# A change to a kernel

A Trainium2 kernel in Tile for eight cores. Each change is traced through the code before it is run; then its result is given, and at the end why.

## The inputs

From the reference program:

~~~python
D_MODEL = 1024
BATCH = 1
SEQ = 256
DEPTH = 2
D_MIX = D_MODEL
CONV_DIM = D_MIX // 4
CONV_K = 3
MLA_HEADS = 8
MLA_NOPE = 64
MLA_ROPE = 32
MLA_V = 64
MLA_Q_RANK = 384
MLA_KV_RANK = 256
LRU_DIM = D_MIX // 4
LRU_BLOCKS = 4
LRU_BW = LRU_DIM // LRU_BLOCKS
LRU_CONV_K = 4
LRU_C = 8.0
ROPE_THETA = 10000.0
Q_BLOCK = 128
D_FF = 3584
N_EXPERTS = 8
TOP_K = 2
N_DENSE = (DEPTH + 1) // 2
N_MOE = DEPTH // 2
DN_ALPHA = (2.0 * DEPTH) ** 0.25
DN_BETA = (8.0 * DEPTH) ** -0.25
LN_EPS = 1e-5
RMS_EPS = 1e-6
IN_SPLITS = (CONV_DIM, CONV_DIM, CONV_DIM, MLA_Q_RANK, MLA_KV_RANK, MLA_ROPE, LRU_DIM, LRU_DIM)
D_IN = sum(IN_SPLITS)
MIX_SPLITS = (CONV_DIM, MLA_HEADS * MLA_V, LRU_DIM)
kernel_name = "hymba_style_conv_mla_rglru_moe_encoder"
~~~

The reference program's inputs, by name, type and shape, before any split over the cores:

~~~text
x: bfloat16 [1, 256, 1024]
ln_in_g: bfloat16 [1024]
ln_in_b: bfloat16 [1024]
w_in: bfloat16 [2, 1024, 1952]
conv_w: bfloat16 [2, 3, 256]
q_norm_g: bfloat16 [2, 384]
w_uq: bfloat16 [2, 384, 768]
kv_norm_g: bfloat16 [2, 256]
w_ukv: bfloat16 [2, 256, 1024]
lru_conv_w: bfloat16 [2, 4, 256]
lru_conv_b: bfloat16 [2, 256]
lru_wa: bfloat16 [2, 2, 4, 64, 64]
lru_ba: bfloat16 [2, 2, 256]
lru_wi: bfloat16 [2, 2, 4, 64, 64]
lru_bi: bfloat16 [2, 2, 256]
lru_lam: bfloat16 [2, 2, 256]
mix_norm_g: bfloat16 [2, 1024]
w_out: bfloat16 [2, 1024, 1024]
ln1_g: bfloat16 [2, 1024]
ln1_b: bfloat16 [2, 1024]
dense_w_gate: bfloat16 [1, 1024, 3584]
dense_w_up: bfloat16 [1, 1024, 3584]
dense_w_down: bfloat16 [1, 3584, 1024]
moe_w_router: bfloat16 [1, 1024, 8]
moe_w_gate: bfloat16 [1, 8, 1024, 3584]
moe_w_up: bfloat16 [1, 8, 1024, 3584]
moe_w_down: bfloat16 [1, 8, 3584, 1024]
ln2_g: bfloat16 [2, 1024]
ln2_b: bfloat16 [2, 1024]
~~~

## The kernel

This version passes the check below. Parts that the changes do not touch are left out, as marked.

~~~python
import numpy as np
from concourse import bass, mybir
F32 = mybir.dt.float32
F16 = mybir.dt.float16
BF16 = mybir.dt.bfloat16
I32 = mybir.dt.int32
ALU = mybir.AluOpType
AF = mybir.ActivationFunctionType
AX = mybir.AxisListType
GROUPS = [list(range(8))]
ALL8 = ("core_a", "core_b", "hbm")
ALPHA = float((2.0 * 2) ** 0.25)
SCALE = float(96 ** -0.5)
def input_shard_spec():
    return {
        "x": (None, ALL8, None),
        "conv_w": (None, None, ALL8),
        "w_uq": (None, None, ALL8),
        "w_ukv": (None, None, ALL8),
        "lru_wa": (None, None, ("core_a", "core_b"), None, "hbm"),
        "lru_wi": (None, None, ("core_a", "core_b"), None, "hbm"),
        "lru_ba": (None, None, ALL8),
# ... lines 23 to 53 left out
def kernel(tc, ins, outs):
    nc = tc.nc
    V, S, G, T, Q = nc.vector, nc.scalar, nc.gpsimd, nc.tensor, nc.sync
    out = outs[0]
    cnp, hnp = _consts()
    cdr = nc.inline_tensor(cnp, "k_const_f32")
    hdr = nc.inline_tensor(hnp, "k_const_f16")
    pid = Q.partition_id()
    own32 = pid * 32
    oth32 = (pid // 2) * 64 + (32 - (pid % 2) * 32)
    def sync_dep(a, b):
        tc.add_manual_dep(
            a.ins, b.ins.name,
            mybir.DependencyInfo(mybir.DependencyClass.Sync, mybir.DependencyReason.DATA),
            reason="pacing",
        )
    from contextlib import ExitStack
    with ExitStack() as es:
        wp = es.enter_context(tc.sbuf_pool(name="wp", bufs=1))
        cp = es.enter_context(tc.sbuf_pool(name="cp", bufs=1))
        bk = es.enter_context(tc.sbuf_pool(name="bk", bufs=1))
        pp = es.enter_context(tc.psum_pool(name="pp", bufs=8))
        def ps(dt=F32, n=512):
            return pp.tile([128, n], dt, name="psb", tag="psb")
        mxs = ExitStack()
        wk = mxs.enter_context(tc.sbuf_pool(name="mx", bufs=1))
        xin = cp.tile([32, 1024], BF16, name="xin")
        S.dma_start(out=xin[:], in_=ins["x"][0])
        cf = cp.tile([128, 640], F32, name="cf")
        rope = wk.tile([128, 512], F32, name="rope")
        ch = cp.tile([128, 192], F16, name="ch")
        S.dma_start(out=ch[:], in_=hdr[:, :])
        S.dma_start(out=cf[:, 0:640], in_=cdr[:, 0:640])
        S.dma_start(out=rope[64:96, :], in_=cdr[64:96, 640:1152])
        pr = cp.tile([128, 128], BF16, name="pr")
        G.memset(pr[:], 0.0)
        def r128(ap):
            return ap.rearrange("(k c) -> k c", c=128)
        S.dma_start(out=pr[0:8, :], in_=r128(ins["ln_in_g"][:]))
        S.dma_start(out=pr[8:16, :], in_=r128(ins["ln_in_b"][:]))
        for i, nm in enumerate(("ln1_g", "ln1_b", "ln2_g", "ln2_b")):
            S.dma_start(out=pr[16 + 16 * i:32 + 16 * i, :], in_=ins[nm][:, :].rearrange("l (k c) -> (l k) c", c=128))
        S.dma_start(out=pr[80:86, :], in_=ins["q_norm_g"][:, :].rearrange("l (k c) -> (l k) c", c=128))
        S.dma_start(out=pr[86:90, :], in_=ins["kv_norm_g"][:, :].rearrange("l (k c) -> (l k) c", c=128))
        for l in range(2):
            mg = ins["mix_norm_g"][l]
            rows = pr[90 + 8 * l:98 + 8 * l, :]
            S.dma_start(out=rows[:, 0:64], in_=mg[256:768].rearrange("(r c) -> r c", c=64))
            S.dma_start(out=rows[:, 64:96], in_=mg[0:256].rearrange("(r c) -> r c", c=32))
            S.dma_start(out=rows[:, 96:128], in_=mg[768:1024].rearrange("(r c) -> r c", c=32))
        pr2 = cp.tile([32, 128], BF16, name="pr2")
        G.memset(pr2[:], 0.0)
        lcw = ins["lru_conv_w"][:, :, :].rearrange("l k c -> (l k) c")
        for j, o in enumerate((own32, own32, oth32)):
            Q.dma_start(out=pr2[0:8, 32 * j:32 * j + 32], in_=lcw[:, bass.ds(o, 32)])
            Q.dma_start(out=pr2[8:10, 32 * j:32 * j + 32], in_=ins["lru_conv_b"][:, bass.ds(o, 32)])
        for j, nm in enumerate(("lru_ba", "lru_bi", "lru_lam")):
            S.dma_start(out=pr2[10 + 2 * j:12 + 2 * j, 0:64], in_=ins[nm][:, :, :].rearrange("l d c -> l (d c)"))
        S.dma_start(out=pr2[16:22, 64:96], in_=ins["conv_w"][:, :, :].rearrange("l k c -> (l k) c"))
        W = [dict() for _ in range(2)]
        def load_mixer(l):
            w = W[l]
            win = ins["w_in"][l].rearrange("(k p) c -> p k c", p=128)
            w["lat"] = []
            for i in range(2):
                t = wp.tile([128, 4, 672], BF16, name="lat%d_%d" % (l, i), tag="D%d" % (3 + i))
                Q.dma_start(out=t[:], in_=win[:, 4 * i:4 * i + 4, 768:1440])
                w["lat"].append(t)
            w["z"] = wk.tile([128, 8, 224], BF16, name="z%d" % l)
            for j, o in enumerate((own32 + 256, own32, own32 + 512, own32 + 1440, own32 + 1696, own32 + 1696, oth32 + 1696)):
                Q.dma_start(out=w["z"][:, :, 32 * j:32 * j + 32], in_=win[:, :, bass.ds(o, 32)])
            w["uq"] = wk.tile([128, 3, 128], BF16, name="uq%d" % l)
            uq = ins["w_uq"][l].rearrange("(k p) c -> p k c", p=128)
            Q.dma_start(out=w["uq"][:, :, 0:96], in_=uq)
            Q.dma_start(out=w["uq"][:, :, 96:112], in_=uq[:, :, 80:96])
            Q.dma_start(out=w["uq"][:, :, 112:128], in_=uq[:, :, 64:80])
            w["ukv"] = wk.tile([128, 2, 128], BF16, name="ukv%d" % l)
            Q.dma_start(out=w["ukv"][:], in_=ins["w_ukv"][l].rearrange("(k p) c -> p k c", p=128))
            hb = (pid % 2) * 32
            for nm in ("lru_wa", "lru_wi"):
                t = wk.tile([96, 2, 32], BF16, name=nm + str(l))
                w[nm] = t
                G.memset(t[:], 0.0)
                src = ins[nm][l, :, 0].rearrange("d r c -> r d c")
                Q.dma_start(out=t[0:32], in_=src[bass.ds(hb, 32)])
                Q.dma_start(out=t[64:96], in_=src[bass.ds(32 - hb, 32)])
        def load_wout(l):
            wo = ins["w_out"][l]
            W[l]["out"] = []
            for i in range(2):
                t = wp.tile([128, 4, 1024], BF16, name="wout%d_%d" % (l, i), tag="D%d" % (5 + i))
                W[l]["out"].append(t)
                Q.dma_start(out=t[0:64], in_=wo[256 + 256 * i:512 + 256 * i].rearrange("(r p) d -> p r d", p=64))
                Q.dma_start(out=t[64:96], in_=wo[128 * i:128 * i + 128].rearrange("(r p) d -> p r d", p=32))
                Q.dma_start(out=t[96:128], in_=wo[768 + 128 * i:896 + 128 * i].rearrange("(r p) d -> p r d", p=32))
        load_mixer(0)
        load_wout(0)
        gsrc = ins["moe_w_gate"][0, 0].rearrange("(k p) c -> p k c", p=128)
        usrc = ins["moe_w_up"][0, 0].rearrange("(k p) c -> p k c", p=128)
        dsrc = ins["moe_w_down"][0, 0].rearrange("(j p) c -> p j c", p=128)
        dg = wp.tile([128, 8, 448], BF16, name="dg", tag="D0")
        du = wp.tile([128, 8, 448], BF16, name="du", tag="D1")
        dd = wp.tile([112, 4, 1024], BF16, name="dd", tag="D2")
        Q.dma_start(out=dg[:], in_=ins["dense_w_gate"][0].rearrange("(k p) c -> p k c", p=128))
        Q.dma_start(out=du[:], in_=ins["dense_w_up"][0].rearrange("(k p) c -> p k c", p=128))
        ddl = Q.dma_start(out=dd[:], in_=ins["dense_w_down"][0].rearrange("(k p) c -> p k c", p=112))
        load_mixer(1)
        hist = [ddl]
        def paced(out_ap, in_ap, lag=3):
            d = Q.dma_start(out=out_ap, in_=in_ap)
            if len(hist) >= lag:
                sync_dep(d, hist[-lag])
            hist.append(d)
            return d
        mg_t, mu_t = [], []
        def load_gate_up(pool, j):
            for ts, src, nm in ((mg_t, gsrc, "mg"), (mu_t, usrc, "mu")):
                t = pool.tile([128, 8, 512], BF16, name="%s%d" % (nm, j))
                ts.append(t)
                for hf in range(2):
                    paced(t[:, 4 * hf:4 * hf + 4, :], src[:, 4 * hf:4 * hf + 4, 512 * j:512 * j + 512])
        for j in range(5):
            load_gate_up(wp, j)
        identh = ch[:, 0:128]
        identb = cp.tile([128, 128], BF16, name="identb")
        V.tensor_copy(identb[:], identh)
        pt_ps = ps(BF16, 1024)
        T.transpose(pt_ps[0:128, 0:128], pr[:], identb[:])
        pt = cp.tile([128, 128], F32, name="pt")
        V.tensor_copy(pt[:], pt_ps[:, 0:128])
        pt2_ps = ps(BF16, 1024)
        T.transpose(pt2_ps[0:128, 0:32], pr2[:], identb[0:32, 0:32])
        pt2 = cp.tile([128, 32], F32, name="pt2")
        V.tensor_copy(pt2[:], pt2_ps[:, 0:32])
        epsb = cp.tile([128, 3], F32, name="epsb")
        for i, v in enumerate((1e-5, 1e-6, 1e-18)):
            G.memset(epsb[:, i:i + 1], v)
        LN_EPS, RMS_EPS, TINY = (epsb[:, i:i + 1] for i in range(3))
        table = {"ins": None}
        def order(a, b):
            tc.add_manual_dep(
                a.ins, b.ins.name,
                mybir.DependencyInfo(mybir.DependencyClass.NoSync, mybir.DependencyReason.DATA),
                reason="activation table order",
            )
        def use_table(name, after=()):
            p = S.preload_act_table_set(name)
            for a in after:
                order(p, a)
            if table["ins"] is not None:
                order(p, table["ins"])
            table["ins"] = p
        def act(*a, **k):
            i = S.activation(*a, **k)
            if table["ins"] is not None:
                order(i, table["ins"])
            return i
        def power(dst, src, eps, p, scale=1.0):
            act(dst, src, AF.Ln, bias=eps, scale=scale)
            return act(dst, dst, AF.Exp, scale=p)
        LNT, TANHT = "natural_log_exp_and_others", "exp_and_others"
        use_table(LNT)
        ones_d, ones1, gmask, iota, tri = (cf[:, 128 * i:128 * i + 128] for i in range(5))
        cosT, sinT = rope[64:96, 0:256], rope[64:96, 256:512]
        lam = pt2[0:64, 14:16]
        sp = cp.tile([64, 8], F32, name="sp")
        nl, e, w1, d1, ln, mk = (cp.tile([64, 2], F32, name="sp%d" % i) for i in range(6))
        S.activation(nl[:], lam, AF.Abs)
        act(e[:], nl[:], AF.Exp, scale=-1.0)
        V.tensor_scalar(out=w1[:], in0=e[:], scalar1=1.0, scalar2=None, op0=ALU.add)
        V.tensor_scalar(out=d1[:], in0=w1[:], scalar1=1.0, scalar2=None, op0=ALU.subtract)
        V.tensor_scalar(out=mk[:], in0=d1[:], scalar1=0.0, scalar2=None, op0=ALU.is_equal)
        act(ln[:], w1[:], AF.Ln)
        V.tensor_add(ln[:], ln[:], mk[:])
        V.tensor_add(d1[:], d1[:], mk[:])
        V.reciprocal(d1[:], d1[:])
        V.tensor_mul(ln[:], ln[:], d1[:])
        V.tensor_mul(ln[:], ln[:], e[:])
        V.tensor_scalar(out=nl[:], in0=lam, scalar1=-1.0, scalar2=0.0, op0=ALU.mult, op1=ALU.max)
        V.tensor_add(ln[:], ln[:], nl[:])
        V.tensor_scalar(out=sp[:, 0:2], in0=ln[:], scalar1=2.0, scalar2=None, op0=ALU.mult)
        V.tensor_scalar(out=sp[:, 2:6], in0=pt2[0:64, 10:14], scalar1=0.5, scalar2=None, op0=ALU.mult)
        xall = cp.tile([128, 8, 256], F16, name="xall", tag="ex0")
        lall = wk.tile([128, 8, 384], F16, name="lall")
        yall = wk.tile([128, 8, 32], F32, name="yall")
        def xchg(dst, src, stream, **kw):
            with tc.collective(replica_groups=GROUPS, shared_outs=[dst[:]], sems=1, stream=stream) as cc:
                inc = cc.remote_dma_broadcast_einops(dst[:], src[:], remote_sem=cc.sems[0], **kw)
                cc.wait_inc(cc.sems[0], inc, acquire=[dst[:]])
        def bc(ap, shape, axis):
            return ap.unsqueeze(axis).to_broadcast(shape)
        def layer_norm(r, gi, bi, nm, then=None):
            st = bk.tile([128, 2, 32], F32, name="ln_st")
            sq = bk.tile([128, 8, 32], F32, name="ln_sq")
            S.activation(sq[:], r[:], AF.Square)
            V.tensor_reduce(out=st[:, 0, :], in_=r[:].rearrange("p k t -> p t k"), axis=AX.X, op=ALU.add)
            V.tensor_reduce(out=st[:, 1, :], in_=sq[:].rearrange("p k t -> p t k"), axis=AX.X, op=ALU.add)
            p_ = ps()
            T.matmul(p_[:, 0:64], ones_d, st[:].rearrange("p a t -> p (a t)"), start=True, stop=True)
            mv = bk.tile([128, 2, 32], F32, name="ln_mv")
            V.tensor_copy(mv[:].rearrange("p a t -> p (a t)"), p_[:, 0:64])
            m2 = bk.tile([128, 32], F32, name="ln_m2")
            V.tensor_mul(m2[:], mv[:, 0, :], mv[:, 0, :])
            V.scalar_tensor_tensor(out=m2[:], in0=mv[:, 1, :], scalar=0.0, in1=m2[:], op0=ALU.add, op1=ALU.subtract)
            rs = bk.tile([128, 32], F32, name="ln_rs")
            last = power(rs[:], m2[:], LN_EPS, -0.5)
            if then:
                use_table(then, [last])
            c = bk.tile([128, 8, 32], F32, name="ln_c")
            sh = [128, 8, 32]
            V.tensor_tensor(c[:], r[:], bc(mv[:, 0, :], sh, 1), ALU.subtract)
            V.tensor_tensor(c[:], c[:], bc(pt[:, gi:gi + 8], sh, 2), ALU.mult)
            V.tensor_tensor(c[:], c[:], bc(rs[:], sh, 1), ALU.mult)
            xo = bk.tile([128, 8, 32], F32, name="x_" + nm, tag="xres", bufs=2)
            V.tensor_tensor(xo[:], c[:], bc(pt[:, bi:bi + 8], sh, 2), ALU.add)
            return xo
        def mixer(l, x):
            w = W[l]
            xh = bk.tile([128, 8, 32], F16, name="xh")
            xl = wk.tile([128, 8, 32], F16, name="xl")
# ... lines 274 to 284 left out
            st = wk.tile([128, 2, 32], F32, name="lat_st")
            sq = wk.tile([128, 5, 32], F32, name="lat_sq", tag="P")
# ... lines 287 to 293 left out
            rs = wk.tile([128, 2, 32], F32, name="lat_rs")
            use_table(TANHT, [power(rs[:].rearrange("p a t -> p (a t)"), p_[:, 0:64], RMS_EPS, -0.5)])
            ln_ = wk.tile([128, 6, 32], F32, name="lat_n", tag="PT")
# ... lines 297 to 304 left out
            lw = wk.tile([128, 2, 6, 32], F16, name="lw", tag="kvc")
# ... lines 306 to 310 left out
            for k in range(8):
                T.matmul(zA[:, 0:256], w["z"][:, k, 0:128], xall[:, :, 32 * k:32 * k + 32], start=(k == 0), stop=(k == 7))
            for k in range(8):
                T.matmul(zB[0:96, 0:256], w["z"][:, k, 128:224], xall[:, :, 32 * k:32 * k + 32], start=(k == 0), stop=(k == 7))
            Y = wk.tile([128, 256], F32, name="Y")
            t1, t2, t3, t4, t5, t6 = (wk.tile([128, 260], F32, name="mt%d" % i) for i in range(6))
            A, B, cb, tc_ = t1, t2[:, 0:256], t3[:, 0:256], t4[:, 0:256]
            xp = wk.tile([96, 260], F32, name="xp")
# ... lines 319 to 321 left out
            S.copy(B[64:96, :], zA[0:32, 0:256])
            V.tensor_tensor(A[64:96, 1:257], zA[64:96, 0:256], B[64:96, :], ALU.mult)
            S.copy(cb[64:96, :], zA[32:64, 0:256])
            xc = wk.tile([96, 256], F32, name="xc")
# ... lines 326 to 328 left out
            xc16 = wk.tile([96, 256], F16, name="xc16")
# ... lines 330 to 352 left out
            uu = wk.tile([64, 256], F32, name="uu")
# ... lines 354 to 371 left out
            for k in range(3):
                for pl in range(2):
                    T.matmul(qk[0:96, 0:256], w["uq"][:, k, 0:96], lv[:, :, pl, k, :], start=(n == 0), stop=(n == 5))
# ... lines 375 to 389 left out
            kvc = wk.tile([128, 2, 8, 32], F16, name="kvc", tag="kvc")
# ... lines 391 to 395 left out
            QK = wk.tile([96, 2, 256], F32, name="QK", tag="QK")
# ... lines 397 to 399 left out
            rt = wk.tile([96, 2, 256], F32, name="rt", tag="rt")
# ... lines 401 to 403 left out
            vs = wk.tile([128, 2, 64], F16, name="vs")
# ... lines 405 to 408 left out
            mx = wk.tile([128, 2], F32, name="mx")
            V.tensor_reduce(out=mx[:], in_=sc[:].rearrange("p (b k) -> p b k", b=2), axis=AX.X, op=ALU.max)
            V.tensor_scalar(out=mx[:], in0=mx[:], scalar1=-SCALE, scalar2=None, op0=ALU.mult)
            P = wk.tile([128, 2, 256], F16, name="P", tag="P")
            sm = wk.tile([128, 2], F32, name="sm")
# ... lines 414 to 416 left out
            dgm = wk.tile([128, 2, 128], F16, name="dgm")
# ... lines 418 to 423 left out
            PT = wk.tile([128, 2, 256], F16, name="PT", tag="PT")
# ... lines 425 to 431 left out
            ysq = wk.tile([128, 8, 32], F32, name="ysq", tag="QK")
            yg = wk.tile([128, 8, 32], F32, name="yg", tag="rt")
            V.tensor_mul(ysq[:], yall[:], yall[:])
            G.tensor_tensor(yg[:], yall[:], bc(pt[:, 90 + 8 * l:98 + 8 * l], [128, 8, 32], 2), ALU.mult)
            ys = wk.tile([128, 32], F32, name="ys")
# ... lines 437 to 439 left out
            yv = wk.tile([128, 32], F32, name="yv")
            power(yv[:], p_[:, 0:32], RMS_EPS, -0.5)
            yn = wk.tile([128, 8, 32], F16, name="yn")
# ... lines 443 to 447 left out
            res = bk.tile([128, 8, 32], F32, name="res")
            V.scalar_tensor_tensor(out=res[:].rearrange("p k t -> p (k t)"), in0=x[:].rearrange("p k t -> p (k t)"), scalar=ALPHA, in1=op[:, 0:256], op0=ALU.mult, op1=ALU.add)
            return layer_norm(res, 16 + 8 * l, 32 + 8 * l, "a%d" % l, then=TANHT)
        def reduce_scatter(pt16, x):
            fall = cp.tile([128, 8, 256], F16, name="fall", tag="ex1")
            with tc.collective(replica_groups=GROUPS, shared_outs=[fall[:]], sems=1, stream="f") as cc:
                inc = cc.remote_dma_broadcast_einops(
                    fall[:].rearrange("p r (b t) -> p r b t", b=8), pt16[:], remote_sem=cc.sems[0], rearrange="R p b (S t) -> S p R b t")
                cc.wait_inc(cc.sems[0], inc, acquire=[fall[:]])
            p_ = ps()
            for r in range(8):
                T.matmul(p_[:, 0:256], identh, fall[:, r, :], start=(r == 0), stop=(r == 7))
            res = bk.tile([128, 8, 32], F32, name="res")
            V.scalar_tensor_tensor(out=res[:].rearrange("p k t -> p (k t)"), in0=x[:].rearrange("p k t -> p (k t)"), scalar=ALPHA, in1=p_[:, 0:256], op0=ALU.mult, op1=ALU.add)
            return res
        def silu_mul(dst, g, u, tmp):
            i = act(tmp, g, AF.Tanh, scale=0.5)
            V.scalar_tensor_tensor(out=tmp, in0=tmp, scalar=1.0, in1=g, op0=ALU.add, op1=ALU.mult)
            V.scalar_tensor_tensor(out=dst, in0=tmp, scalar=0.5, in1=u, op0=ALU.mult, op1=ALU.mult)
            return i
        md = {}
        def load_down(i):
            md[i] = wp.tile([128, 4, 1024], BF16, name="md%d" % i, tag="D%d" % i)
            paced(md[i][:], dsrc[:, 4 * i:4 * i + 4, :])
        x0 = wk.tile([128, 8, 32], F32, name="x0", tag="rt")
        xp_ = ps(BF16, 1024)
        for k in range(8):
            T.transpose(xp_[:, 32 * k:32 * k + 32], xin[:, 128 * k:128 * k + 128], identb[0:32, 0:32])
        V.tensor_copy(x0[:].rearrange("p k t -> p (k t)"), xp_[:, 0:256])
        x = layer_norm(x0, 0, 8, "in")
        x = mixer(0, x)
        load_wout(1)
        for i in range(3):
            pass
        xh = bk.tile([128, 8, 32], F16, name="xh")
        V.tensor_copy(xh[:], x[:])
        xchg(xall, xh[:].rearrange("p k t -> p (k t)"), "x", repeat="R p f -> S p R f")
        hT = bk.tile([112, 4, 256], F16, name="hT", tag="xt")
        for c in range(4):
            gu = ps()
            for o, wt in ((0, dg), (256, du)):
                for k in range(8):
                    T.matmul(gu[0:112, o:o + 256], wt[:, k, 112 * c:112 * c + 112], xall[:, :, 32 * k:32 * k + 32], start=(k == 0), stop=(k == 7))
            tmp = bk.tile([128, 256], F32, name="ftmp", tag="ftmp", bufs=2)
            last = silu_mul(hT[:, c], gu[0:112, 0:256], gu[0:112, 256:512], tmp[0:112])
        use_table(LNT, [last])
        part = bk.tile([128, 8, 256], F16, name="part")
# ... lines 495 to 501 left out
        x = layer_norm(reduce_scatter(part, x), 48, 64, "b0")
        for i in range(3):
            load_down(i)
        x = mixer(1, x)
        mxs.close()
        wk = lk = es.enter_context(tc.sbuf_pool(name="lk", bufs=1, reuse_waits="tile"))
        for j in (5, 6):
            load_gate_up(lk, j)
        for i in range(3, 7):
            load_down(i)
        xh = bk.tile([128, 8, 32], F16, name="xh")
# ... lines 513 to 516 left out
        xt = bk.tile([32, 1024], F16, name="xt", tag="xt")
        S.copy(xt[:], tp[0:32, :])
        xg = cp.tile([128, 2, 1024], F16, name="xg", tag="ex0")
        xchg(xg, xt, "x", repeat="R (a h) c -> S (R a) h c", sizes=dict(h=2))
        wr = cp.tile([128, 8, 8], BF16, name="wr")
        S.dma_start(out=wr[:], in_=ins["moe_w_router"][0].rearrange("(k p) e -> p k e", p=128))
        wrf = cp.tile([128, 8, 8], F32, name="wrf")
# ... lines 524 to 527 left out
        lg = wk.tile([32, 8], F32, name="lg")
        V.tensor_copy(lg[:], rp[0:32, 0:8])
        m8 = wk.tile([32, 8], F32, name="m8")
        V.max(m8[:], lg[:])
        nm1 = wk.tile([32, 2], F32, name="nm1")
        V.tensor_scalar(out=nm1[:, 0:1], in0=m8[:, 0:1], scalar1=-1.0, scalar2=None, op0=ALU.mult)
        ee = wk.tile([32, 16], F32, name="ee")
# ... lines 535 to 538 left out
        V.tensor_scalar(out=lg[:], in0=lg[:], scalar1=m8[:, 1:2], scalar2=nm1[:, 1:2], op0=ALU.is_ge, op1=ALU.mult)
        gates = wk.tile([32, 8], F32, name="gates")
        V.tensor_mul(gates[:], lg[:], ee[:, 0:8])
        C = cp.tile([128, 2], F32, name="C")
        xchg(C, gates, "g", rearrange="R (a h) S -> S (R a) h", sizes=dict(h=2))
        M = wk.tile([128, 2], F32, name="M")
        V.tensor_scalar(out=M[:], in0=C[:], scalar1=0.0, scalar2=None, op0=ALU.is_gt)
# ... lines 546 to 548 left out
        slot = wk.tile([128, 8], F32, name="slot")
# ... lines 550 to 552 left out
        V.tensor_scalar(out=slot[:, 2:4], in0=slot[:, 0:2], scalar1=128.0, scalar2=None, op0=ALU.subtract)
        cnt = wk.tile([128, 1], I32, name="cnt")
        V.tensor_add(cnt[:], slot[:, 6:7], slot[:, 7:8])
        pout = bk.tile([128, 8, 256], F16, name="part")
        def experts(first):
            so = 0 if first else 2
            s01 = wk.tile([128, 2, 128], F16, name="s01")
            sg = wk.tile([128, 2, 128], F16, name="sg")
            for h in range(2):
                V.tensor_scalar(out=s01[:, h], in0=iota, scalar1=slot[:, so + h:so + h + 1], scalar2=M[:, h:h + 1], op0=ALU.is_equal, op1=ALU.mult)
                V.tensor_scalar(out=sg[:, h], in0=iota, scalar1=slot[:, so + h:so + h + 1], scalar2=C[:, h:h + 1], op0=ALU.is_equal, op1=ALU.mult)
            xe = wk.tile([128, 8, 128], F16, name="xe")
            for q in range(2):
                gp = ps()
                for i in range(4):
                    b = 4 * q + i
                    for h in range(2):
                        T.matmul(gp[:, 128 * i:128 * i + 128], xg[:, h, 128 * b:128 * b + 128], s01[:, h], start=(h == 0), stop=(h == 1))
                (V.tensor_copy if q else S.copy)(xe[:, 4 * q:4 * q + 4].rearrange("p a s -> p (a s)"), gp[:])
            gtp = ps(F16, 1024)
            for h in range(2):
                T.transpose(gtp[:, 128 * h:128 * h + 128], sg[:, h], identh)
            GT = wk.tile([128, 2, 128], F16, name="GT")
            V.tensor_copy(GT[:].rearrange("p h t -> p (h t)"), gtp[:, 0:256])
            hts = (cp.tile([128, 16, 128], F16, name="hta", tag="ex1"), wk.tile([128, 12, 128], F16, name="htb"))
            for j2 in range(14):
                gu = ps()
                for o, wt in ((0, mg_t), (256, mu_t)):
                    for i in range(2):
                        j = 2 * j2 + i
                        for k in range(8):
                            T.matmul(gu[:, o + 128 * i:o + 128 * i + 128], wt[j // 4][:, k, 128 * (j % 4):128 * (j % 4) + 128], xe[:, k], start=(k == 0), stop=(k == 7))
                tmp = bk.tile([128, 256], F32, name="ftmp", tag="ftmp", bufs=2)
                silu_mul(hts[j2 // 8][:, 2 * (j2 % 8):2 * (j2 % 8) + 2].rearrange("p a s -> p (a s)"), gu[:, 0:256], gu[:, 256:512], tmp[:])
            d0, d1_ = ps(), ps()
            for j in range(28):
                for o, dp in ((0, d0), (512, d1_)):
                    T.matmul(dp[:], hts[j // 16][:, j % 16], md[j // 4][:, j % 4, o:o + 512], start=(j == 0), stop=(j == 27))
            fe = wk.tile([128, 1024], F16, name="fe")
            S.copy(fe[:, 0:512], d0[:])
            V.tensor_copy(fe[:, 512:1024], d1_[:])
            for b2 in range(4):
                dp = ps()
                for i in range(2):
                    b = 2 * b2 + i
                    T.matmul(dp[:, 256 * i:256 * i + 256], fe[:, 128 * b:128 * b + 128], GT[:].rearrange("s h t -> s t h"), start=True, stop=True)
                dst = pout[:, 2 * b2:2 * b2 + 2].rearrange("p a t -> p (a t)")
                if first:
                    (V.tensor_copy if b2 % 2 else S.copy)(dst, dp[:])
                else:
                    V.tensor_add(dst, dst, dp[:])
# ... lines 604 to 609 left out
        x = layer_norm(reduce_scatter(pout, x), 56, 72, "b1")
        xb = wk.tile([128, 8, 32], BF16, name="xb")
# ... lines 612 to 615 left out
        ob = bk.tile([32, 1024], BF16, name="ob", tag="xt")
        S.copy(ob[:, 0:512], tp[0:32, 0:512])
        V.tensor_copy(ob[:, 512:1024], tp[0:32, 512:1024])
        of = cp.tile([128, 2, 1024], BF16, name="of", tag="ex0")
        xchg(of, ob, "o", repeat="R (a h) c -> S (R a) h c", sizes=dict(h=2))
        Q.dma_start(out=out[0].rearrange("(p h) d -> p h d", h=2), in_=of[:])
~~~

## The check

Each version is built for the chip and then run in the instruction-level simulator with its race detector on. The run must end, and the outputs must be finite and agree with the reference within bounds. A version can fail by a data race, a semaphore race, a deadlock, NaN or inf, wrong values, a read of memory that it has not written, or a refusal by the build. The simulator fills memory that was never written with NaN and refuses most reads of bytes that still belong to an earlier tile. Tile gives a tile its slot at its first write; tiles of one tag take their slots in the order in which the code first writes them, while other ready work may be reordered; a deadlock over slots is found when the kernel is built. The race detector takes semaphore waits and drains, with what follows from them, as order. Queue order serves between TensorE's matmuls and transposes, except in the row-tile case below; on another engine it does not order a compute instruction's write after an earlier compute instruction's read, whatever the distance. It also counts as data races, when nothing orders them, two engines on one PSUM bank and 32-partition quadrant, reads included; two matmuls from different row tiles of one tiling mode into one bank and quadrant; and two Pool instructions in which different Q7 cores both read or both write the same 16 partitions, the cores being counted from each operand's start partition. A wait on an engine's compute instruction covers its earlier compute instructions. Most reads of SBUF or PSUM bytes last written under another tensor's name are refused, padding included.

## Change 1, to the kernel above

~~~diff
--- before.py
+++ after.py
@@ -79,112 +79,124 @@
         wk = mxs.enter_context(tc.sbuf_pool(name="mx", bufs=1))
         xin = cp.tile([32, 1024], BF16, name="xin")
         S.dma_start(out=xin[:], in_=ins["x"][0])
-        cf = cp.tile([128, 640], F32, name="cf")
-        rope = wk.tile([128, 512], F32, name="rope")
         ch = cp.tile([128, 192], F16, name="ch")
         S.dma_start(out=ch[:], in_=hdr[:, :])
-        S.dma_start(out=cf[:, 0:640], in_=cdr[:, 0:640])
-        S.dma_start(out=rope[64:96, :], in_=cdr[64:96, 640:1152])
-        pr = cp.tile([128, 128], BF16, name="pr")
-        G.memset(pr[:], 0.0)
+        pr0 = cp.tile([16, 128], BF16, name="pr0")
         def r128(ap):
             return ap.rearrange("(k c) -> k c", c=128)
-        S.dma_start(out=pr[0:8, :], in_=r128(ins["ln_in_g"][:]))
-        S.dma_start(out=pr[8:16, :], in_=r128(ins["ln_in_b"][:]))
-        for i, nm in enumerate(("ln1_g", "ln1_b", "ln2_g", "ln2_b")):
-            S.dma_start(out=pr[16 + 16 * i:32 + 16 * i, :], in_=ins[nm][:, :].rearrange("l (k c) -> (l k) c", c=128))
-        S.dma_start(out=pr[80:86, :], in_=ins["q_norm_g"][:, :].rearrange("l (k c) -> (l k) c", c=128))
-        S.dma_start(out=pr[86:90, :], in_=ins["kv_norm_g"][:, :].rearrange("l (k c) -> (l k) c", c=128))
-        for l in range(2):
-            mg = ins["mix_norm_g"][l]
-            rows = pr[90 + 8 * l:98 + 8 * l, :]
-            S.dma_start(out=rows[:, 0:64], in_=mg[256:768].rearrange("(r c) -> r c", c=64))
-            S.dma_start(out=rows[:, 64:96], in_=mg[0:256].rearrange("(r c) -> r c", c=32))
-            S.dma_start(out=rows[:, 96:128], in_=mg[768:1024].rearrange("(r c) -> r c", c=32))
+        S.dma_start(out=pr0[0:8, :], in_=r128(ins["ln_in_g"][:]))
+        S.dma_start(out=pr0[8:16, :], in_=r128(ins["ln_in_b"][:]))
+        cones = cp.tile([128, 128], F32, name="cones")
+        S.dma_start(out=cones[:], in_=cdr[:, 0:128])
+        cf = cp.tile([128, 512], F32, name="cf")
+        rope = wk.tile([128, 512], F32, name="rope")
+        pr = cp.tile([128, 128], BF16, name="pr")
         pr2 = cp.tile([32, 128], BF16, name="pr2")
-        G.memset(pr2[:], 0.0)
-        lcw = ins["lru_conv_w"][:, :, :].rearrange("l k c -> (l k) c")
-        for j, o in enumerate((own32, own32, oth32)):
-            Q.dma_start(out=pr2[0:8, 32 * j:32 * j + 32], in_=lcw[:, bass.ds(o, 32)])
-            Q.dma_start(out=pr2[8:10, 32 * j:32 * j + 32], in_=ins["lru_conv_b"][:, bass.ds(o, 32)])
-        for j, nm in enumerate(("lru_ba", "lru_bi", "lru_lam")):
-            S.dma_start(out=pr2[10 + 2 * j:12 + 2 * j, 0:64], in_=ins[nm][:, :, :].rearrange("l d c -> l (d c)"))
-        S.dma_start(out=pr2[16:22, 64:96], in_=ins["conv_w"][:, :, :].rearrange("l k c -> (l k) c"))
+        V.memset(pr[:], 0.0)
+        V.memset(pr2[:], 0.0)
+        state = {"gate": None}
+        def gate(inst):
+            state["gate"] = inst
+        def ld(out_ap, in_ap):
+            d = Q.dma_start(out=out_ap, in_=in_ap)
+            if state["gate"] is not None:
+                sync_dep(d, state["gate"])
+            return d
         W = [dict() for _ in range(2)]
+        def load_lat(l):
+            win = ins["w_in"][l].rearrange("(k p) c -> p k c", p=128)
+            W[l]["lat"] = []
+            for i in range(2):
+                t = wp.tile([128, 4, 672], BF16, name="lat%d_%d" % (l, i), tag="D%d" % (3 + i))
+                ld(t[:], win[:, 4 * i:4 * i + 4, 768:1440])
+                W[l]["lat"].append(t)
         def load_mixer(l):
             w = W[l]
             win = ins["w_in"][l].rearrange("(k p) c -> p k c", p=128)
-            w["lat"] = []
-            for i in range(2):
-                t = wp.tile([128, 4, 672], BF16, name="lat%d_%d" % (l, i), tag="D%d" % (3 + i))
-                Q.dma_start(out=t[:], in_=win[:, 4 * i:4 * i + 4, 768:1440])
-                w["lat"].append(t)
-            w["z"] = wk.tile([128, 8, 224], BF16, name="z%d" % l)
-            for j, o in enumerate((own32 + 256, own32, own32 + 512, own32 + 1440, own32 + 1696, own32 + 1696, oth32 + 1696)):
-                Q.dma_start(out=w["z"][:, :, 32 * j:32 * j + 32], in_=win[:, :, bass.ds(o, 32)])
-            w["uq"] = wk.tile([128, 3, 128], BF16, name="uq%d" % l)
-            uq = ins["w_uq"][l].rearrange("(k p) c -> p k c", p=128)
-            Q.dma_start(out=w["uq"][:, :, 0:96], in_=uq)
-            Q.dma_start(out=w["uq"][:, :, 96:112], in_=uq[:, :, 80:96])
-            Q.dma_start(out=w["uq"][:, :, 112:128], in_=uq[:, :, 64:80])
+            z = w["z"] = wk.tile([128, 8, 224], BF16, name="z%d" % l)
+            for j, o in ((0, own32), (1, own32 + 256), (2, own32 + 512), (3, own32 + 1440), (4, own32 + 1696), (6, oth32 + 1696)):
+                ld(z[:, :, 32 * j:32 * j + 32], win[:, :, bass.ds(o, 32)])
+            uq_ = w["uq"] = wk.tile([128, 3, 128], BF16, name="uq%d" % l)
+            ld(uq_[:, :, 0:96], ins["w_uq"][l].rearrange("(k p) c -> p k c", p=128))
             w["ukv"] = wk.tile([128, 2, 128], BF16, name="ukv%d" % l)
-            Q.dma_start(out=w["ukv"][:], in_=ins["w_ukv"][l].rearrange("(k p) c -> p k c", p=128))
+            ld(w["ukv"][:], ins["w_ukv"][l].rearrange("(k p) c -> p k c", p=128))
             hb = (pid % 2) * 32
             for nm in ("lru_wa", "lru_wi"):
                 t = wk.tile([96, 2, 32], BF16, name=nm + str(l))
                 w[nm] = t
                 G.memset(t[:], 0.0)
                 src = ins[nm][l, :, 0].rearrange("d r c -> r d c")
-                Q.dma_start(out=t[0:32], in_=src[bass.ds(hb, 32)])
-                Q.dma_start(out=t[64:96], in_=src[bass.ds(32 - hb, 32)])
-        def load_wout(l):
+                ld(t[0:32], src[bass.ds(hb, 32)])
+                ld(t[64:96], src[bass.ds(32 - hb, 32)])
+            G.tensor_copy(z[:, :, 160:192], z[:, :, 128:160])
+            G.tensor_copy(uq_[:, :, 96:112], uq_[:, :, 80:96])
+            G.tensor_copy(uq_[:, :, 112:128], uq_[:, :, 64:80])
+        def load_wout(l, halves=(0, 1)):
             wo = ins["w_out"][l]
-            W[l]["out"] = []
-            for i in range(2):
+            W[l].setdefault("out", [])
+            for i in halves:
                 t = wp.tile([128, 4, 1024], BF16, name="wout%d_%d" % (l, i), tag="D%d" % (5 + i))
                 W[l]["out"].append(t)
-                Q.dma_start(out=t[0:64], in_=wo[256 + 256 * i:512 + 256 * i].rearrange("(r p) d -> p r d", p=64))
-                Q.dma_start(out=t[64:96], in_=wo[128 * i:128 * i + 128].rearrange("(r p) d -> p r d", p=32))
-                Q.dma_start(out=t[96:128], in_=wo[768 + 128 * i:896 + 128 * i].rearrange("(r p) d -> p r d", p=32))
+                ld(t[0:64], wo[256 + 256 * i:512 + 256 * i].rearrange("(r p) d -> p r d", p=64))
+                ld(t[64:96], wo[128 * i:128 * i + 128].rearrange("(r p) d -> p r d", p=32))
+                ld(t[96:128], wo[768 + 128 * i:896 + 128 * i].rearrange("(r p) d -> p r d", p=32))
+        load_lat(0)
         load_mixer(0)
-        load_wout(0)
+        G.dma_start(out=pr[80:86, :], in_=ins["q_norm_g"][:, :].rearrange("l (k c) -> (l k) c", c=128))
+        G.dma_start(out=pr[86:90, :], in_=ins["kv_norm_g"][:, :].rearrange("l (k c) -> (l k) c", c=128))
+        lcw = ins["lru_conv_w"][:, :, :].rearrange("l k c -> (l k) c")
+        for j, o in ((0, own32), (2, oth32)):
+            Q.dma_start(out=pr2[0:8, 32 * j:32 * j + 32], in_=lcw[:, bass.ds(o, 32)])
+            Q.dma_start(out=pr2[8:10, 32 * j:32 * j + 32], in_=ins["lru_conv_b"][:, bass.ds(o, 32)])
+        V.tensor_copy(pr2[0:10, 32:64], pr2[0:10, 0:32])
+        for j, nm in enumerate(("lru_ba", "lru_bi", "lru_lam")):
+            G.dma_start(out=pr2[10 + 2 * j:12 + 2 * j, 0:64], in_=ins[nm][:, :, :].rearrange("l d c -> l (d c)"))
+        G.dma_start(out=pr2[16:22, 64:96], in_=ins["conv_w"][:, :, :].rearrange("l k c -> (l k) c"))
+        for i, nm in enumerate(("ln1_g", "ln1_b", "ln2_g", "ln2_b")):
+            G.dma_start(out=pr[16 + 16 * i:32 + 16 * i, :], in_=ins[nm][:, :].rearrange("l (k c) -> (l k) c", c=128))
+        for l in range(2):
+            mg = ins["mix_norm_g"][l]
+            rows = pr[90 + 8 * l:98 + 8 * l, :]
+            G.dma_start(out=rows[:, 0:64], in_=mg[256:768].rearrange("(r c) -> r c", c=64))
+            G.dma_start(out=rows[:, 64:96], in_=mg[0:256].rearrange("(r c) -> r c", c=32))
+            G.dma_start(out=rows[:, 96:128], in_=mg[768:1024].rearrange("(r c) -> r c", c=32))
+        S.dma_start(out=rope[64:96, :], in_=cdr[64:96, 640:1152])
+        S.dma_start(out=cf[:], in_=cdr[:, 128:640])
+        wr = cp.tile([128, 8, 8], BF16, name="wr")
+        G.dma_start(out=wr[:], in_=ins["moe_w_router"][0].rearrange("(k p) e -> p k e", p=128))
         gsrc = ins["moe_w_gate"][0, 0].rearrange("(k p) c -> p k c", p=128)
         usrc = ins["moe_w_up"][0, 0].rearrange("(k p) c -> p k c", p=128)
         dsrc = ins["moe_w_down"][0, 0].rearrange("(j p) c -> p j c", p=128)
         dg = wp.tile([128, 8, 448], BF16, name="dg", tag="D0")
         du = wp.tile([128, 8, 448], BF16, name="du", tag="D1")
         dd = wp.tile([112, 4, 1024], BF16, name="dd", tag="D2")
-        Q.dma_start(out=dg[:], in_=ins["dense_w_gate"][0].rearrange("(k p) c -> p k c", p=128))
-        Q.dma_start(out=du[:], in_=ins["dense_w_up"][0].rearrange("(k p) c -> p k c", p=128))
-        ddl = Q.dma_start(out=dd[:], in_=ins["dense_w_down"][0].rearrange("(k p) c -> p k c", p=112))
-        load_mixer(1)
-        hist = [ddl]
-        def paced(out_ap, in_ap, lag=3):
-            d = Q.dma_start(out=out_ap, in_=in_ap)
-            if len(hist) >= lag:
-                sync_dep(d, hist[-lag])
-            hist.append(d)
-            return d
-        mg_t, mu_t = [], []
-        def load_gate_up(pool, j):
-            for ts, src, nm in ((mg_t, gsrc, "mg"), (mu_t, usrc, "mu")):
-                t = pool.tile([128, 8, 512], BF16, name="%s%d" % (nm, j))
-                ts.append(t)
-                for hf in range(2):
-                    paced(t[:, 4 * hf:4 * hf + 4, :], src[:, 4 * hf:4 * hf + 4, 512 * j:512 * j + 512])
-        for j in range(5):
-            load_gate_up(wp, j)
+        mg_t, mu_t = {}, {}
+        def load_ff(which, j, pool=None):
+            ts, src, nm = ((mg_t, gsrc, "mg"), (mu_t, usrc, "mu"))[which]
+            t = (pool or wp).tile([128, 8, 512], BF16, name="%s%d" % (nm, j))
+            ts[j] = t
+            for hf in range(2):
+                ld(t[:, 4 * hf:4 * hf + 4, :], src[:, 4 * hf:4 * hf + 4, 512 * j:512 * j + 512])
         identh = ch[:, 0:128]
         identb = cp.tile([128, 128], BF16, name="identb")
         V.tensor_copy(identb[:], identh)
-        pt_ps = ps(BF16, 1024)
-        T.transpose(pt_ps[0:128, 0:128], pr[:], identb[:])
         pt = cp.tile([128, 128], F32, name="pt")
-        V.tensor_copy(pt[:], pt_ps[:, 0:128])
-        pt2_ps = ps(BF16, 1024)
-        T.transpose(pt2_ps[0:128, 0:32], pr2[:], identb[0:32, 0:32])
         pt2 = cp.tile([128, 32], F32, name="pt2")
-        V.tensor_copy(pt2[:], pt2_ps[:, 0:32])
+        pin = cp.tile([128, 16], F32, name="pin")
+        x0 = wk.tile([128, 8, 32], F32, name="x0", tag="rt")
+        def load_x0():
+            xp_ = ps(BF16, 1024)
+            for k in range(8):
+                T.transpose(xp_[:, 32 * k:32 * k + 32], xin[:, 128 * k:128 * k + 128], identb[0:32, 0:32])
+            T.transpose(xp_[:, 256:272], pr0[:], identb[0:16, 0:16])
+            V.tensor_copy(x0[:].rearrange("p k t -> p (k t)"), xp_[:, 0:256])
+            V.tensor_copy(pin[:], xp_[:, 256:272])
+        def params():
+            pt_ps = ps(BF16, 1024)
+            T.transpose(pt_ps[0:128, 0:128], pr[:], identb[:])
+            T.transpose(pt_ps[0:128, 128:160], pr2[:], identb[0:32, 0:32])
+            V.tensor_copy(pt[:], pt_ps[:, 0:128])
+            V.tensor_copy(pt2[:], pt_ps[:, 128:160])
         epsb = cp.tile([128, 3], F32, name="epsb")
         for i, v in enumerate((1e-5, 1e-6, 1e-18)):
             G.memset(epsb[:, i:i + 1], v)
@@ -213,26 +225,28 @@
             return act(dst, dst, AF.Exp, scale=p)
         LNT, TANHT = "natural_log_exp_and_others", "exp_and_others"
         use_table(LNT)
-        ones_d, ones1, gmask, iota, tri = (cf[:, 128 * i:128 * i + 128] for i in range(5))
+        ones_d = cones[:]
+        ones1, gmask, iota, tri = (cf[:, 128 * i:128 * i + 128] for i in range(4))
         cosT, sinT = rope[64:96, 0:256], rope[64:96, 256:512]
-        lam = pt2[0:64, 14:16]
         sp = cp.tile([64, 8], F32, name="sp")
-        nl, e, w1, d1, ln, mk = (cp.tile([64, 2], F32, name="sp%d" % i) for i in range(6))
-        S.activation(nl[:], lam, AF.Abs)
-        act(e[:], nl[:], AF.Exp, scale=-1.0)
-        V.tensor_scalar(out=w1[:], in0=e[:], scalar1=1.0, scalar2=None, op0=ALU.add)
-        V.tensor_scalar(out=d1[:], in0=w1[:], scalar1=1.0, scalar2=None, op0=ALU.subtract)
-        V.tensor_scalar(out=mk[:], in0=d1[:], scalar1=0.0, scalar2=None, op0=ALU.is_equal)
-        act(ln[:], w1[:], AF.Ln)
-        V.tensor_add(ln[:], ln[:], mk[:])
-        V.tensor_add(d1[:], d1[:], mk[:])
-        V.reciprocal(d1[:], d1[:])
-        V.tensor_mul(ln[:], ln[:], d1[:])
-        V.tensor_mul(ln[:], ln[:], e[:])
-        V.tensor_scalar(out=nl[:], in0=lam, scalar1=-1.0, scalar2=0.0, op0=ALU.mult, op1=ALU.max)
-        V.tensor_add(ln[:], ln[:], nl[:])
-        V.tensor_scalar(out=sp[:, 0:2], in0=ln[:], scalar1=2.0, scalar2=None, op0=ALU.mult)
-        V.tensor_scalar(out=sp[:, 2:6], in0=pt2[0:64, 10:14], scalar1=0.5, scalar2=None, op0=ALU.mult)
+        def decay_rates():
+            lam = pt2[0:64, 14:16]
+            nl, e, w1, d1, ln, mk = (cp.tile([64, 2], F32, name="sp%d" % i) for i in range(6))
+            S.activation(nl[:], lam, AF.Abs)
+            act(e[:], nl[:], AF.Exp, scale=-1.0)
+            V.tensor_scalar(out=w1[:], in0=e[:], scalar1=1.0, scalar2=None, op0=ALU.add)
+            V.tensor_scalar(out=d1[:], in0=w1[:], scalar1=1.0, scalar2=None, op0=ALU.subtract)
+            V.tensor_scalar(out=mk[:], in0=d1[:], scalar1=0.0, scalar2=None, op0=ALU.is_equal)
+            act(ln[:], w1[:], AF.Ln)
+            V.tensor_add(ln[:], ln[:], mk[:])
+            V.tensor_add(d1[:], d1[:], mk[:])
+            V.reciprocal(d1[:], d1[:])
+            V.tensor_mul(ln[:], ln[:], d1[:])
+            V.tensor_mul(ln[:], ln[:], e[:])
+            V.tensor_scalar(out=nl[:], in0=lam, scalar1=-1.0, scalar2=0.0, op0=ALU.mult, op1=ALU.max)
+            V.tensor_add(ln[:], ln[:], nl[:])
+            V.tensor_scalar(out=sp[:, 0:2], in0=ln[:], scalar1=2.0, scalar2=None, op0=ALU.mult)
+            V.tensor_scalar(out=sp[:, 2:6], in0=pt2[0:64, 10:14], scalar1=0.5, scalar2=None, op0=ALU.mult)
         xall = cp.tile([128, 8, 256], F16, name="xall", tag="ex0")
         lall = wk.tile([128, 8, 384], F16, name="lall")
         yall = wk.tile([128, 8, 32], F32, name="yall")
@@ -242,7 +256,7 @@
                 cc.wait_inc(cc.sems[0], inc, acquire=[dst[:]])
         def bc(ap, shape, axis):
             return ap.unsqueeze(axis).to_broadcast(shape)
-        def layer_norm(r, gi, bi, nm, then=None):
+        def layer_norm(r, g, b, nm, then=None):
             st = bk.tile([128, 2, 32], F32, name="ln_st")
             sq = bk.tile([128, 8, 32], F32, name="ln_sq")
             S.activation(sq[:], r[:], AF.Square)
@@ -262,12 +276,12 @@
             c = bk.tile([128, 8, 32], F32, name="ln_c")
             sh = [128, 8, 32]
             V.tensor_tensor(c[:], r[:], bc(mv[:, 0, :], sh, 1), ALU.subtract)
-            V.tensor_tensor(c[:], c[:], bc(pt[:, gi:gi + 8], sh, 2), ALU.mult)
+            V.tensor_tensor(c[:], c[:], bc(g, sh, 2), ALU.mult)
             V.tensor_tensor(c[:], c[:], bc(rs[:], sh, 1), ALU.mult)
             xo = bk.tile([128, 8, 32], F32, name="x_" + nm, tag="xres", bufs=2)
-            V.tensor_tensor(xo[:], c[:], bc(pt[:, bi:bi + 8], sh, 2), ALU.add)
+            V.tensor_tensor(xo[:], c[:], bc(b, sh, 2), ALU.add)
             return xo
-        def mixer(l, x):
+        def mixer(l, x, after_x, after_l, after_y):
             w = W[l]
             xh = bk.tile([128, 8, 32], F16, name="xh")
             xl = wk.tile([128, 8, 32], F16, name="xl")
@@ -309,7 +323,10 @@
             lv = lall[:].rearrange("p r (a b t) -> p r a b t", a=2, b=6)
             zA, zB = ps(), ps()
             for k in range(8):
-                T.matmul(zA[:, 0:256], w["z"][:, k, 0:128], xall[:, :, 32 * k:32 * k + 32], start=(k == 0), stop=(k == 7))
+                zi = T.matmul(zA[:, 0:256], w["z"][:, k, 0:128], xall[:, :, 32 * k:32 * k + 32], start=(k == 0), stop=(k == 7))
+                if k == 0:
+                    gate(zi)
+                    after_x()
             for k in range(8):
                 T.matmul(zB[0:96, 0:256], w["z"][:, k, 128:224], xall[:, :, 32 * k:32 * k + 32], start=(k == 0), stop=(k == 7))
             Y = wk.tile([128, 256], F32, name="Y")
@@ -319,9 +336,9 @@
             G.memset(A[64:96, :], 0.0)
             G.memset(xp[:], 0.0)
             S.copy(xp[:, 1:257], zB[0:96, 0:256])
-            S.copy(B[64:96, :], zA[0:32, 0:256])
+            S.copy(B[64:96, :], zA[32:64, 0:256])
             V.tensor_tensor(A[64:96, 1:257], zA[64:96, 0:256], B[64:96, :], ALU.mult)
-            S.copy(cb[64:96, :], zA[32:64, 0:256])
+            S.copy(cb[64:96, :], zA[0:32, 0:256])
             xc = wk.tile([96, 256], F32, name="xc")
             V.tensor_scalar(out=xc[:], in0=xp[:, 0:256], scalar1=pt2[0:96, 4 * l:4 * l + 1], scalar2=pt2[0:96, 8 + l:9 + l], op0=ALU.mult, op1=ALU.add)
             for k in range(1, 4):
@@ -371,7 +388,10 @@
             n = 0
             for k in range(3):
                 for pl in range(2):
-                    T.matmul(qk[0:96, 0:256], w["uq"][:, k, 0:96], lv[:, :, pl, k, :], start=(n == 0), stop=(n == 5))
+                    qi = T.matmul(qk[0:96, 0:256], w["uq"][:, k, 0:96], lv[:, :, pl, k, :], start=(n == 0), stop=(n == 5))
+                    if n == 0:
+                        gate(qi)
+                        after_l()
                     n += 1
             n = 0
             for k in range(2):
@@ -431,7 +451,8 @@
             xchg(yall, Y, "y", rearrange="R p (S t) -> S p R t")
             ysq = wk.tile([128, 8, 32], F32, name="ysq", tag="QK")
             yg = wk.tile([128, 8, 32], F32, name="yg", tag="rt")
-            V.tensor_mul(ysq[:], yall[:], yall[:])
+            gate(V.tensor_mul(ysq[:], yall[:], yall[:]))
+            after_y()
             G.tensor_tensor(yg[:], yall[:], bc(pt[:, 90 + 8 * l:98 + 8 * l], [128, 8, 32], 2), ALU.mult)
             ys = wk.tile([128, 32], F32, name="ys")
             V.tensor_reduce(out=ys[:], in_=ysq[:].rearrange("p k t -> p t k"), axis=AX.X, op=ALU.add)
@@ -447,8 +468,8 @@
                     T.matmul(op[:, 32 * b:32 * b + 32], w["out"][r // 4][:, r % 4, 128 * b:128 * b + 128], yn[:, r, :], start=(r == 0), stop=(r == 7))
             res = bk.tile([128, 8, 32], F32, name="res")
             V.scalar_tensor_tensor(out=res[:].rearrange("p k t -> p (k t)"), in0=x[:].rearrange("p k t -> p (k t)"), scalar=ALPHA, in1=op[:, 0:256], op0=ALU.mult, op1=ALU.add)
-            return layer_norm(res, 16 + 8 * l, 32 + 8 * l, "a%d" % l, then=TANHT)
-        def reduce_scatter(pt16, x):
+            return layer_norm(res, pt[:, 16 + 8 * l:24 + 8 * l], pt[:, 32 + 8 * l:40 + 8 * l], "a%d" % l, then=TANHT)
+        def reduce_scatter(pt16, x, then=None):
             fall = cp.tile([128, 8, 256], F16, name="fall", tag="ex1")
             with tc.collective(replica_groups=GROUPS, shared_outs=[fall[:]], sems=1, stream="f") as cc:
                 inc = cc.remote_dma_broadcast_einops(
@@ -456,7 +477,10 @@
                 cc.wait_inc(cc.sems[0], inc, acquire=[fall[:]])
             p_ = ps()
             for r in range(8):
-                T.matmul(p_[:, 0:256], identh, fall[:, r, :], start=(r == 0), stop=(r == 7))
+                fi = T.matmul(p_[:, 0:256], identh, fall[:, r, :], start=(r == 0), stop=(r == 7))
+                if r == 0 and then:
+                    gate(fi)
+                    then()
             res = bk.tile([128, 8, 32], F32, name="res")
             V.scalar_tensor_tensor(out=res[:].rearrange("p k t -> p (k t)"), in0=x[:].rearrange("p k t -> p (k t)"), scalar=ALPHA, in1=p_[:, 0:256], op0=ALU.mult, op1=ALU.add)
             return res
@@ -468,17 +492,37 @@
         md = {}
         def load_down(i):
             md[i] = wp.tile([128, 4, 1024], BF16, name="md%d" % i, tag="D%d" % i)
-            paced(md[i][:], dsrc[:, 4 * i:4 * i + 4, :])
-        x0 = wk.tile([128, 8, 32], F32, name="x0", tag="rt")
-        xp_ = ps(BF16, 1024)
-        for k in range(8):
-            T.transpose(xp_[:, 32 * k:32 * k + 32], xin[:, 128 * k:128 * k + 128], identb[0:32, 0:32])
-        V.tensor_copy(x0[:].rearrange("p k t -> p (k t)"), xp_[:, 0:256])
-        x = layer_norm(x0, 0, 8, "in")
-        x = mixer(0, x)
-        load_wout(1)
-        for i in range(3):
-            pass
+            ld(md[i][:], dsrc[:, 4 * i:4 * i + 4, :])
+        load_x0()
+        x = layer_norm(x0, pin[:, 0:8], pin[:, 8:16], "in")
+        params()
+        def seg0x():
+            decay_rates()
+            load_wout(0, (0,))
+        def seg0l():
+            load_wout(0, (1,))
+            ld(dg[:], ins["dense_w_gate"][0].rearrange("(k p) c -> p k c", p=128))
+            ld(du[:], ins["dense_w_up"][0].rearrange("(k p) c -> p k c", p=128))
+            ld(dd[:], ins["dense_w_down"][0].rearrange("(k p) c -> p k c", p=112))
+        def seg0y():
+            load_lat(1)
+        def segE():
+            load_mixer(1)
+            load_wout(1)
+            load_ff(0, 0)
+        def segF():
+            load_ff(1, 0)
+        def seg1x():
+            load_ff(0, 1)
+        def seg1l():
+            load_ff(1, 1)
+            load_ff(0, 2)
+            load_ff(1, 2)
+            load_ff(0, 3)
+        def seg1y():
+            load_ff(1, 3)
+            load_ff(0, 4)
+        x = mixer(0, x, seg0x, seg0l, seg0y)
         xh = bk.tile([128, 8, 32], F16, name="xh")
         V.tensor_copy(xh[:], x[:])
         xchg(xall, xh[:].rearrange("p k t -> p (k t)"), "x", repeat="R p f -> S p R f")
@@ -487,7 +531,10 @@
             gu = ps()
             for o, wt in ((0, dg), (256, du)):
                 for k in range(8):
-                    T.matmul(gu[0:112, o:o + 256], wt[:, k, 112 * c:112 * c + 112], xall[:, :, 32 * k:32 * k + 32], start=(k == 0), stop=(k == 7))
+                    ei = T.matmul(gu[0:112, o:o + 256], wt[:, k, 112 * c:112 * c + 112], xall[:, :, 32 * k:32 * k + 32], start=(k == 0), stop=(k == 7))
+                    if c == 0 and o == 0 and k == 0:
+                        gate(ei)
+                        segE()
             tmp = bk.tile([128, 256], F32, name="ftmp", tag="ftmp", bufs=2)
             last = silu_mul(hT[:, c], gu[0:112, 0:256], gu[0:112, 256:512], tmp[0:112])
         use_table(LNT, [last])
@@ -499,16 +546,10 @@
                 for c in range(4):
                     T.matmul(dp[:, 256 * i:256 * i + 256], dd[:, c, 128 * b:128 * b + 128], hT[:, c], start=(c == 0), stop=(c == 3))
             (V.tensor_copy if b2 % 2 else S.copy)(part[:, 2 * b2:2 * b2 + 2].rearrange("p a t -> p (a t)"), dp[:])
-        x = layer_norm(reduce_scatter(part, x), 48, 64, "b0")
-        for i in range(3):
-            load_down(i)
-        x = mixer(1, x)
+        x = layer_norm(reduce_scatter(part, x, segF), pt[:, 48:56], pt[:, 64:72], "b0")
+        x = mixer(1, x, seg1x, seg1l, seg1y)
         mxs.close()
         wk = lk = es.enter_context(tc.sbuf_pool(name="lk", bufs=1, reuse_waits="tile"))
-        for j in (5, 6):
-            load_gate_up(lk, j)
-        for i in range(3, 7):
-            load_down(i)
         xh = bk.tile([128, 8, 32], F16, name="xh")
         V.tensor_copy(xh[:], x[:])
         tp = ps(F16, 1024)
@@ -518,8 +559,6 @@
         S.copy(xt[:], tp[0:32, :])
         xg = cp.tile([128, 2, 1024], F16, name="xg", tag="ex0")
         xchg(xg, xt, "x", repeat="R (a h) c -> S (R a) h c", sizes=dict(h=2))
-        wr = cp.tile([128, 8, 8], BF16, name="wr")
-        S.dma_start(out=wr[:], in_=ins["moe_w_router"][0].rearrange("(k p) e -> p k e", p=128))
         wrf = cp.tile([128, 8, 8], F32, name="wrf")
         G.tensor_copy(wrf[:], wr[:])
         rp = ps()
@@ -542,7 +581,13 @@
         C = cp.tile([128, 2], F32, name="C")
         xchg(C, gates, "g", rearrange="R (a h) S -> S (R a) h", sizes=dict(h=2))
         M = wk.tile([128, 2], F32, name="M")
-        V.tensor_scalar(out=M[:], in0=C[:], scalar1=0.0, scalar2=None, op0=ALU.is_gt)
+        gate(V.tensor_scalar(out=M[:], in0=C[:], scalar1=0.0, scalar2=None, op0=ALU.is_gt))
+        load_ff(1, 4)
+        for j in (5, 6):
+            load_ff(0, j, lk)
+            load_ff(1, j, lk)
+        for i in range(7):
+            load_down(i)
         sp_ = ps()
         T.matmul(sp_[:, 0:2], tri, M[:], start=True, stop=True)
         T.matmul(sp_[:, 2:4], ones1, M[:], start=True, stop=True)
@@ -607,7 +652,7 @@
         with tc.If(n_routed > 128):
             experts(False)
         use_table(LNT)
-        x = layer_norm(reduce_scatter(pout, x), 56, 72, "b1")
+        x = layer_norm(reduce_scatter(pout, x), pt[:, 56:64], pt[:, 72:80], "b1")
         xb = wk.tile([128, 8, 32], BF16, name="xb")
         V.tensor_copy(xb[:], x[:])
         tp = ps(BF16, 1024)
~~~

### Trace

1. The hunks in order.
 - Loads: `cf` shrinks to 512 columns, `cones` takes constants 0:128, `pr0` takes the input-norm rows, and memsets of `pr`/`pr2` move to V.
 - `ld` adds a Sync edge to `state["gate"]`. `load_lat` (tags D3, D4) is split off, G copies make the duplicate columns of `z` and `uq_`, and `load_wout` takes halves.
 - Parameter loads move to G, and `wr` moves up. `mg_t`/`mu_t` become dicts; `load_x0` and `params` each share one PSUM bank.
 - `decay_rates` becomes a function called in mixer 0. `layer_norm` takes slices.
 - `zA` rows 0:32 and 32:64 swap. Gates are set at `zi`, `qi`, `ysq`, `ei`, `fi` and `M`, with seg functions; loads of `md` and of gate/up tiles 5, 6 follow `M`.

2. Are the constants still in place? Before, `cf` blocks 0..4 were ones_d, ones1, gmask, iota, tri. Now `cones` holds `cdr[:, 0:128]` and `cf` holds `cdr[:, 128:640]`, cut into `range(4)`. Block 0 is ones1 from column 128, and block 3 is tri from 512. The five names keep their columns, whatever `_consts` (left out) puts there.

3. Who writes the parameter rows? `pr` is zeroed whole, then rows 16:80 (four of 16), 80:86, 86:90 and 90:106 are loaded. Rows 0:16 stay zero. Their old readers `pt[:, 0:8]` and `[:, 8:16]` became `pin[:, 0:8]` and `pin[:, 8:16]`, from `pr0` rows 0:8 and 8:16. The other calls use 16+8l, 32+8l, 48:56/64:72 and 56:64/72:80, equal to the old gi/bi.

4. `pr2`: j = 0 and 2 load columns 0:32 and 64:96 of rows 0:10; `V.tensor_copy(pr2[0:10, 32:64], pr2[0:10, 0:32])` supplies j = 1, which had the same offset `own32`. The copy starts at partition 0 and its read follows both DMAs under one tile name, so Tile puts the waits in. The memset covers the remainder, so the transpose meets no unwritten byte.

5. Does the reordering of `z` change values? Before: block 0 = own32+256, block 1 = own32, with B from `zA[0:32]` and cb from `zA[32:64]`. Now block 0 = own32 and block 1 = own32+256, with B from `zA[32:64]` and cb from `zA[0:32]`. B still gets +256 and cb still gets +0. Block 5 is copied from block 4, both own32+1696. In `uq_`, 96:112 takes 80:96 and 112:128 takes 64:80, the old DRAM columns. The G copies touch SBUF only, start at partition 0 and span 128, so each Q7 core keeps its own 16 partitions.

6. PSUM in `load_x0`: eight bf16 transposes fill columns 0:256 with K = 32, then `pr0` with K = 16 fills 256:272. All start at row 0, and 16 is even, so the paired 2-byte writes stay aligned. V reads only 0:272. In `params`, K = 128 fills 0:128 and K = 32 fills 128:160 of one bank. Could this be the row-tile race? The check names different row tiles of one tiling mode. A full-array transpose and a 32-row one at row 0 are not two row positions of one mode, so queue order serves. Neither accumulates, so cleared written-bits cost nothing.

7. Does `decay_rates` run in time and under a proper table? `params()` precedes `mixer(0, ...)`, so `pt2` is written. The call sits at the first `zA` matmul, before the RG-LRU code (left out) where `sp` is expected to be read. But `use_table(TANHT, ...)` came earlier in the mixer, so `act(ln[:], w1[:], AF.Ln)` is ordered after a preload of `exp_and_others`, which is not the ln set. Would Ln give garbage? The Trainium skill's ScalarE page says a missing function does not fault but gives wrong results, and that a pass normally places a load before each activation that needs one. `preload_act_table_set` then only places a load early, and the mismatch costs table switches. The printed lines show nothing that disables that pass; a residual risk remains.

8. Slots, tag by tag. D0..D2: dg, du, dd, then md0..md2. D3/D4: lat0, lat1, md3/md4. D5/D6: wout0, wout1, md5/md6. `load_lat(1)` comes at `after_y` of layer 0, after the lat0 readers. wout1 in segE follows the mixer 0 output matmuls. All md loads follow M, after mixer 1. First writes therefore come after the old readers in code order.

9. Can a gate form a cycle? Every gate instruction is traced before its `ld` calls: `zi` before wout0, `ei` before `load_mixer(1)`, `M` before md. None needs a later Q load: `zi` reads z0 (ungated), `qi` reads uq0 (ungated), `ei` reads dg (gated on `qi`), and mixer 1's `zi` reads z1 (gated on `ei`). G's copy of z1 waits on a DMA gated at `ei`, which needs only the earlier xall exchange, so the next exchange on G is merely delayed. The chain is acyclic.

10. Is every expert tile loaded? mg: 0 segE, 1 seg1x, 2 and 3 seg1l, 4 seg1y, 5 and 6 lk. mu: 0 segF, 1 and 2 seg1l, 3 seg1y, 4 after M, 5 and 6 lk. Indices `j // 4` run 0..6 and find keys. md runs 0..6. `W[l]["out"]` appends half 0, then half 1, so `r // 4` holds.

11. Space in bytes, per partition. wp: 7×8192 + 10×8192 = 139264. cp, at 32-byte padding: 15264 before, plus `pr0` 256 and `pin` 64, with `cones` cancelled by `cf`: 15584. bk: 14592. That makes 169440; of about 208 KiB that leaves about 43,400. lk: 32768 + 8704 (s01, sg, xe, GT, htb, fe) + 512 + about 288 = 42272, so about 1,100 spare. mx: about 40224. The growth is 320 and both visible sums fit; unprinted tiles cannot be added.

12. `after_x`, `segE` and `segF` run inside open accumulation groups. They trace V, S, G and DMA work and allocate no PSUM tile, so no matmul enters the group's bank. `x0` keeps tag "rt" and is written before `rt` and `yg`.

13. Weighing: no certain fault was found. The riskiest new access is the Ln of `decay_rates` under the tanh table, closed by the automatic load before such an activation; next come the shared bank in `params` (queue order) and the margin of about 1,100 bytes. The forecast is that the version passes.

Verdict before the run: it passes the check (chance of passing: 77 in 100).

### Result

The version passed the check.

## Why change 1 passed

A near version read memory that it had not written, or went out of bounds:

~~~text
concourse.bass_interp.WorkerFailure: Worker process crashed during simulation: 1 (exit code 1), 2 (exit code 1), 3 (exit code 1), 4 (exit code 1), 5 (exit code 1), 6 (exit code 1), 7 (exit code 1), 8 (exit code 1)
Worker 1 raised RuntimeError: Attempt to read data for sbuf tensor pt_182 (id: 26) accessed memory that's uninitialized
(The other workers' errors are in this exception's `raised`, and on stderr.)
~~~

From that version to this one:

~~~diff
--- before.py
+++ after.py
@@ -496,6 +496,6 @@
         load_x0()
         x = layer_norm(x0, pin[:, 0:8], pin[:, 8:16], "in")
+        params()
         def seg0x():
-            params()
             decay_rates()
             load_wout(0, (0,))
~~~

The order could most easily have broken at the first read of `pt`. The change turned the straight-line write of `pt` into a function, `params()`, and gave the input norm its own tile `pin`, so `layer_norm(x0, pin[:, 0:8], pin[:, 8:16], "in")` no longer needs `pt`. Every printed reader of `pt` follows the `after_x()` call of mixer 0, and moving the one call `params()` ahead of the mixer removes the fault, so the read that failed stands in the left-out lines of mixer 0 before that call. The latent normalization stands there, and the q and kv norm gains are loaded into `pr[80:86, :]` and `pr[86:90, :]`, which suggests that it is the reader.

The near version called `params()` inside `seg0x`, which runs as `after_x()` at `k == 0` of the `zA` loop, after that code. Tile derives dependencies from the order in which the code issues accesses. A read placed before the write has no writer to wait for, and the later write can only wait for that read. The message names `pt_182` as uninitialized, which fits.

Here `params()` stands between `layer_norm(x0, ...)` and `x = mixer(0, x, seg0x, seg0l, seg0y)`, so its `V.tensor_copy(pt[:], pt_ps[:, 0:128])` precedes every reader. In the kernel before the change the same copy stood in line, ahead of `x0`. That a read of memory not yet written fails the check is in the check's text and in the message.

The trace in hindsight. Step 7 came nearest: it notes that `params()` precedes `mixer(0, ...)`, but only for `pt2`, and step 3 traces the columns of `pt` without asking when the first reader runs. The place where the near version broke was not examined.

Step 9: "which needs only the earlier xall exchange" is false; `ei` also needs `dg`, whose load is gated on `qi`. The chain is still acyclic.

The sums of step 11 recount correctly. Step 7's Ln under the tanh table rested on a pass of the compiler back end and on left-out readers of `sp`; in the simulator the values agree with the reference, while the chip was not run. The result also settles the shared bank of `params` for the race detector, and the space.

To carry over. When straight-line setup becomes a function called later, list every reader of each tile it writes, and check that the call stands before the first one in code order, including callbacks invoked in the middle of another function.
